# A change to a kernel

A Trainium2 kernel in raw Bass for eight cores. Each change is traced through the code before it is run; then its result is given, and at the end why.

## The inputs

From the reference program:

~~~python
D_MODEL = 1024
BATCH = 16
SEQ = 2048
DEPTH = 1
CHUNK = 64
SC_W = D_MODEL
SC_K = 3
RG_W = 1280
RG_HEADS = 16
RG_HEAD_DIM = RG_W // RG_HEADS
RG_K = 4
LRU_C = 8.0
EPS = 1e-6
P_IN = 4 * SC_W + 2 * RG_W + 2 * D_MODEL
kernel_name = "hybrid_shortconv_rglru_gated_merge_block"
def setup_inputs(seed: int = 0) -> dict:
    key = jax.random.key(seed)
    ks = jax.random.split(key, 24)
    f32 = jnp.float32
    L, D = DEPTH, D_MODEL
    nrm = lambda k, shp, sc: jax.random.normal(k, shp, f32) * sc
    u = jax.random.uniform(ks[15], (L, RG_W), f32, 0.9, 0.999)
    s_l = u ** (1.0 / LRU_C)
    rg_lambda = jnp.log(s_l) - jnp.log1p(-s_l)
    return {
        "x": nrm(ks[0], (BATCH, SEQ, D), 1.0),
        "c": nrm(ks[1], (BATCH, D), 1.0),
        "w_ada": nrm(ks[2], (L, D, 3 * D), 0.5 * D ** -0.5),
        "b_ada": nrm(ks[3], (L, 3 * D), 0.02),
        "g_norm": 1.0 + nrm(ks[4], (L, D), 0.02),
        "w_in": nrm(ks[5], (L, D, P_IN), D ** -0.5),
        "sc_conv_w": nrm(ks[6], (L, SC_K, SC_W), SC_K ** -0.5),
        "sc_conv_b": nrm(ks[7], (L, SC_W), 0.02),
        "sc_w_out": nrm(ks[8], (L, SC_W, D), SC_W ** -0.5),
        "rg_conv_w": nrm(ks[9], (L, RG_K, RG_W), RG_K ** -0.5),
        "rg_conv_b": nrm(ks[10], (L, RG_W), 0.02),
        "rg_w_a": nrm(ks[11], (L, RG_HEADS, RG_HEAD_DIM, RG_HEAD_DIM), RG_HEAD_DIM ** -0.5),
        "rg_b_a": nrm(ks[12], (L, RG_W), 0.02),
        "rg_w_x": nrm(ks[13], (L, RG_HEADS, RG_HEAD_DIM, RG_HEAD_DIM), RG_HEAD_DIM ** -0.5),
        "rg_b_x": nrm(ks[14], (L, RG_W), 0.02),
        "rg_lambda": rg_lambda,
        "rg_w_out": nrm(ks[16], (L, RG_W, D), RG_W ** -0.5),
        "b_merge": nrm(ks[17], (L, 2, D), 0.02),
        "w_out": nrm(ks[18], (L, D, D), D ** -0.5),
        "g_final": 1.0 + nrm(ks[19], (D,), 0.02),
    }
~~~

## The kernel

This version passes the check below. Parts that the changes do not touch are left out, as marked.

~~~python
import numpy as np
import concourse.bass as bass
import concourse.mybir as mybir
from concourse.bass_utils import run_bass_kernel_spmd
F32 = mybir.dt.float32
BF16 = mybir.dt.bfloat16
AF = mybir.ActivationFunctionType
ALU = mybir.AluOpType
ENGS = ("pe", "act", "dve", "pool", "sp")
NCORES = 8
D = 1024
SEQ = 2048
TT = 512
NT = 8
RGW = 1280
NRC = 10
HD = 80
EPS = 1e-6
NSLOT = 5
LATE = tuple(range(8))
NSHARE = 6
WOUT_AT = ("M", 0, 2)
LEND5 = [("A", 0, j) for j in range(8)]
LEND6 = [("A", 0, j) for j in range(8)] + [("R", 0, q) for q in range(5)]
LEND7 = LEND6
SLACK = 30.0
PAD = 16
X1_AT = 2
KAT = 2
class Buf:
    __slots__ = ("name", "w", "r", "dsem")
    def __init__(self, name):
        self.name = name
        self.w = None
        self.r = []
        self.dsem = None
class Op:
    __slots__ = ("idx", "e", "fn", "raw", "order", "dur", "lat", "nbytes", "dsem", "pos", "fin", "due", "first")
    def __init__(self, idx, e, fn, dur, lat, nbytes, dsem):
        self.idx, self.e, self.fn, self.dur, self.lat, self.nbytes, self.dsem = idx, e, fn, dur, lat, nbytes, dsem
        self.raw, self.order = set(), set()
        self.pos = None
        self.fin = None
        self.due = None
        self.first = False
class Sched:
    def __init__(self, nc):
        self.nc = nc
        self.ops = []
        self.semobj = {}
        for e in ENGS:
            self.semobj["s_" + e] = nc.alloc_semaphore("s_" + e)
        self.nbuf = 0
    def buf(self, name=None):
        self.nbuf += 1
        return Buf(f"{name or 'b'}_{self.nbuf}")
    def _record(self, e, fn, reads, writes, dur, lat, nbytes=0, dsem=None):
        o = Op(len(self.ops), e, fn, dur, lat, nbytes, dsem)
        self.ops.append(o)
        for b in reads:
# ... lines 61 to 74 left out
        return o
    def op(self, e, fn, reads=(), writes=(), dur=0.7, lat=0.08):
        for b in writes:
            if b.name.startswith("bank") and e == "pe" and b.w is not None and self.ops[b.w].e == "pe" and not b.r and b not in reads:
                raise AssertionError(f"PSUM {b.name} re-allocated before its consumers were emitted")
        return self._record(e, fn, reads, writes, dur, lat)
    def dma(self, e, fn, reads=(), writes=(), track=None, nbytes=1 << 20, first=False):
        tb = track or (writes[0] if writes else reads[0])
        if tb.dsem is None:
            tb.dsem = {}
        if e not in tb.dsem:
            tb.dsem[e] = f"d_{tb.name}_{e}"
            self.semobj[tb.dsem[e]] = self.nc.alloc_semaphore(tb.dsem[e])
        o = self._record(e, fn, reads, writes, 0.35 if e == "sp" else 0.8, 1.5, nbytes, tb.dsem[e])
        o.first = first
        return o
# ... lines 91 to 174 left out
    def emit(self, last=()):
# ... lines 176 to 179 left out
        for e in ENGS:
            for i in streams[e]:
                o = ops[i]
                if o.dsem is not None:
                    count[o.dsem] = count.get(o.dsem, 0) + 16
                    o.pos = (o.dsem, count[o.dsem])
                else:
# ... lines 187 to 189 left out
        def run(e):
            def body(engine):
                seen = {}
                def need(tokens):
                    want = {}
                    for sem, val in tokens:
                        if seen.get(sem, 0) < val and want.get(sem, 0) < val:
                            want[sem] = val
                    for sem, val in want.items():
                        seen[sem] = val
                        engine.wait_ge(sched.semobj[sem], val)
                for i in streams[e]:
                    o = ops[i]
                    need([ops[d].pos for d in sorted(o.raw)]
                         + [ops[d].pos for d in sorted(o.order) if e != "pe" or ops[d].e != e])
                    o.fn(engine).then_inc(sched.semobj[o.pos[0]], 16 if o.dsem is not None else 1)
                if e == "sp":
                    need([o.pos for o in last])
            return body
        with self.nc.Block() as block:
            block.tensor(run("pe"))
            block.scalar(run("act"))
            block.vector(run("dve"))
            block.gpsimd(run("pool"))
            block.sync(run("sp"))
OFF_B, OFF_C, OFF_V, OFF_G, OFF_RV, OFF_RG, OFF_MA, OFF_MB = 0, 1024, 2048, 3072, 4096, 5376, 6656, 7680
MCOLS = 34 * 128
RUN = 2048
MROW = MCOLS * RUN // 4096
def piece_columns():
    pcs = []
    for j in range(8):
        pcs.append([OFF_C + 128 * j, OFF_V + 128 * j, OFF_G + 128 * j, OFF_B + 128 * j])
    for q in range(5):
        pcs.append([OFF_RV + 128 * (2 * q), OFF_RG + 128 * (2 * q),
                    OFF_RV + 128 * (2 * q + 1), OFF_RG + 128 * (2 * q + 1)])
    return pcs
P_A0, P_R0, P_M0, NPIECE = 0, 8, 13, 21
def gate_pairs():
    pairs = []
    for j in range(NRC):
        heads = set(range((128 * j) // HD, (128 * j + 127) // HD + 1))
        ins = set()
        for h in heads:
            for d in range(HD * h, HD * h + HD):
                ins.add(d // 128)
        for i in sorted(ins):
            pairs.append((j, i))
    return pairs
GPAIRS = gate_pairs()
NGP = len(GPAIRS)
C_SCW, C_SCB, C_RGW, C_RGB, C_RBA, C_RBX, C_LAM, C_BM, C_GN, C_BADA = 0, 24, 32, 72, 82, 92, 102, 112, 128, 136
NCST = 168
H0 = ("P0 P1 P2 P3 A0 T0 T1 B0 T2 T3 a0 b0 A1 B1 a1 b1 R0 R1 A2 B2 a2 b2 A3 B3 R2 G0 a3 b3 R3 G1 R4 G2 A4 B4 R5 G3 a4 b4 R6 G4 "
      "A5 B5 R7 G5 a5 b5 R8 G6 A6 B6 R9 G7 A7 B7 G8 G9")
H2 = ("r0 r1 Z0 r2 Z1 Y0 g0 r3 Y1 g1 r4 Z2 g2 Y2 r5 Z3 g3 r6 Y3 g4 Z4 r7 g5 Y4 r8 Z5 g6 Y5 r9 Z6 g7 P0 P1 Y6 g8 V0 Z7 P2 g9 V1 P3 Y7 "
      "L0 a6 O0 T0 L1 b6 O1 T1 L2 a7 O2 T2 L3 O3 T3 b7")
MIXR = ("R0 R1 Z0 Y0 R2 Z1 G0 R3 Y1 G1 R4 Z2 G2 Y2 R5 Z3 G3 R6 Y3 G4 Z4 R7 G5 Y4 R8 Z5 G6 Y5 R9 Z6 G7 P0 P1 Y6 G8 Z7 P2 G9 P3 Y7")
MIXA = "A0 B0 L0 A1 B1 L1 O0 A2 B2 T0 L2 O1 A3 T1 B3 L3 O2 A4 B4 T2 O3 A5 B5 T3 A6 B6 A7 B7"
LAST = "Z0 Y0 Z1 Y1 Z2 Y2 Z3 Y3 Z4 Y4 Z5 Y5 Z6 Y6 Z7 L0 L1 Y7 O0 L2 O1 L3 O2 O3"
def program():
    p = [("P", 0, s) for s in range(4)]
    for q in range(4):
        p += [("ADA", q), ("T", 0, q)]
        if q == KAT:
            p += [("K", k) for k in range(q + 1)]
        elif q > KAT:
            p += [("K", q)]
    p += [("PRM",)]
    def add(text, i, im, ip):
        for word in text.split():
            k, j = word[0], int(word[1:])
            if k == "V":
                p.append(("GATE", j))
                continue
            t = im if k in "ZYLO" else ip if k in "PT" else 1 if k in "rgab" else i
            if t < NT:
                p.append((k.upper(), t, j))
    add(H0, 0, 0, 1)
    add(H2, 0, 0, 2)
    for i in range(2, NT):
        add(MIXR, i, i - 1, i + 1)
        add(MIXA, i, i - 1, i + 1)
    add(LAST, NT, NT - 1, NT)
    return p
def piece_of(it):
    k = it[0]
    if k == "ADA":
        return ("ada", it[1])
    if k == "K":
        return ("A", 0, 0)
    if k == "GATE":
        return ("gt", it[1])
    if k == "R":
        return ("R", it[1], it[2] // 2)
    if k in "AB":
        return ("A", 0 if it[1] == 1 and it[2] < NSHARE else it[1], it[2])
    if k in "ZY":
        return ("M", it[1], it[2])
    return None
def build_nc():
    nc = bass.Bass("TRN2", target_bir_lowering=False)
    x_d = nc.dram_tensor("x", [NT * TT, D], F32, kind="ExternalInput").ap()
    wall_d = nc.dram_tensor("wall", [P_M0, 128, 4096 // RUN, RUN + PAD], F32, kind="ExternalInput").ap()
    wm_d = nc.dram_tensor("wm", [8, 128, 4096 // RUN, MROW + PAD], F32, kind="ExternalInput").ap()
    wada_d = nc.dram_tensor("wada", [6, 128, 4096 // RUN, RUN + PAD], F32, kind="ExternalInput").ap()
    wout_d = nc.dram_tensor("wout", [128, 8192 // RUN, RUN + PAD], F32, kind="ExternalInput").ap()
    wg_d = nc.dram_tensor("wg", [128, 4, NGP * 64 + PAD], F32, kind="ExternalInput").ap()
    cst_d = nc.dram_tensor("cst", [128, NCST], F32, kind="ExternalInput").ap()
    rows_d = nc.dram_tensor("rows", [128, 2048], F32, kind="ExternalInput").ap()
    ct_d = nc.dram_tensor("ct", [128, 16], F32, kind="ExternalInput").ap()
    out_d = nc.dram_tensor("out", [NT * TT, D], F32, kind="ExternalOutput").ap()
    wsc_d = nc.dram_tensor("wsc", [NPIECE, 128, MCOLS], BF16, kind="Internal").ap()
    S = Sched(nc)
    def sb(shape, dtype, name):
        return nc.alloc_sbuf_tensor(f"{name}_s", list(shape), dtype)
    def sbs(n, shape, dtype, name):
        return [sb(shape, dtype, f"{name}{k}") for k in range(n)], [S.buf(f"{name}{k}") for k in range(n)]
    ring, ringB = sbs(NSLOT, [128, MCOLS], BF16, "ring")
    wout = sb([128, 8, 1024], BF16, "wout"); woutB = S.buf("wout")
    wg = sb([128, 2, NGP, 128], BF16, "wg"); wgB = S.buf("wg")
    hT, hTB = sbs(2, [128, 8, TT], BF16, "hT")
    hTB = [[S.buf(f"hT{h}q{q}") for q in range(4)] for h in range(2)]
    NXB = 3
    xbuf, xbufB = sbs(NXB, [128, D], F32, "xb")
    gatebc = sb([128, 2, D], F32, "gatebc"); gatebcB = S.buf("gatebc")
    gfin = sb([128, D], F32, "gfin"); gfinB = S.buf("gfin")
    slr = gfin[:].bitcast(BF16)
    pbuf, pbufB = sbs(2, [128, 2 + TT], F32, "pbuf")
    ubuf, ubufB = sbs(2, [128, TT], F32, "ubuf")
    gbuf, gbufB = sbs(2, [128, TT], F32, "gbuf")
    pa_0 = sb([128, 8, TT], BF16, "pa"); paB_0 = [S.buf(f"pa{j}") for j in range(8)]
    pa_1 = ring[NSLOT - 1][:, 0:8 * TT].rearrange("p (k t) -> p k t", k=8); paB_1 = [S.buf(f"pb{j}") for j in range(8)]
    prg = sb([128, 2, NRC, TT], BF16, "prg"); prgB = [[S.buf(f"prg{h}{j}") for j in range(NRC)] for h in range(2)]
    rbuf, rbufB = sbs(2, [128, 3 + TT], F32, "rbuf")
    vbuf = sb([128, 4, TT], F32, "vbuf"); vbufB = [S.buf(f"vbuf{k}") for k in range(4)]
    vb, vbB = sbs(4, [128, TT], BF16, "vb")
    NSG = 6
    sgb = sb([128, NSG, TT], F32, "sgb"); sgbB = [S.buf(f"sgb{k}") for k in range(NSG)]
    NG = 3
    trb, trbB = sbs(NG, [128, TT], F32, "trb")
    tib, tibB = sbs(NG, [128, TT], F32, "tib")
    ab, abB = sbs(NG, [128, TT], F32, "ab")
    merged = sb([128, 8, TT], BF16, "merged"); mergedB = [S.buf(f"mg{j}") for j in range(8)]
    xn1 = merged[:].rearrange("p k t -> p (k t)").rearrange("p (s d) -> p s d", s=4)
    xn_at = {}
    def xn_of(i):
        if i == 1:
            return [xn1[:, s, :] for s in range(4)], [mergedB[2 * s:2 * s + 2] for s in range(4)]
        ks = [(xn_at.setdefault(i, r_ctr[0]) + s) % NSG for s in range(4)]
        return [sgb[:, k, :].bitcast(BF16) for k in ks], [[sgbB[k]] for k in ks]
    ident = sb([128, 128], BF16, "ident"); identB = S.buf("ident")
    identf = vbuf[:, 0, 0:128]
    ones = vbuf[:, 0, 128:256]
    junkB = vbufB[0]
    mhalf = sb([128, 1], F32, "mhalf"); constB = S.buf("const")
    cst = sb([128, NCST], F32, "cst"); cstB = S.buf("cst")
    ctt = sb([128, 16], F32, "ctt"); cttB = S.buf("ctt")
    prm = sb([128, 128], F32, "prm"); prmB = S.buf("prm")
    Q_SCW, Q_SCB, Q_RBA, Q_RBX, Q_CL, Q_HCL, Q_BM, Q_G, Q_SH, Q_C16 = 0, 24, 32, 42, 52, 62, 72, 88, 104, 120
    adaB = [S.buf(f"ada{q}") for q in range(4)]
    slb = sb([128, 8, 2], BF16, "slb"); slB = S.buf("sl")
    slt = sb([128, 16], F32, "slt")
    tmpc = sb([128, 40], F32, "tmpc"); tmpcB = S.buf("tmpc")
    ss = sb([128, 32], F32, "ss")
    haloA = sb([128, 8, 2], F32, "haloA"); haloAB = [S.buf(f"hA{j}") for j in range(8)]
    haloR = sb([128, NRC, 3], F32, "haloR"); haloRB = [S.buf(f"hR{j}") for j in range(NRC)]
    hst = sb([128, NRC], F32, "hst"); hstB = [S.buf(f"hs{j}") for j in range(NRC)]
    stat = sb([128, 16], F32, "stat"); statB = [S.buf(f"st{k}") for k in range(16)]
    NBK = 7
    banks = [nc.alloc_psum_tensor(f"bank{k}", [128, TT], F32) for k in range(NBK)]
    bankB = [S.buf(f"bank{k}") for k in range(NBK)]
    pst = nc.alloc_psum_tensor("pst", [128, 2, TT], BF16); pstB = S.buf("pst")
    bctr = [0]
    def nb():
        k = bctr[0] % NBK
        bctr[0] += 1
        return banks[k], bankB[k]
    MM = 0.213
    T_PS = {0: 0.5, 1: 0.59, 2: 0.88}
    T_SB = {0: 0.53, 1: 0.63, 2: 0.9}
    def act(fn, reads, writes, nap=0, psum=False, dur=None):
        S.op("act", fn, reads=reads, writes=writes, dur=dur or (T_PS if psum else T_SB)[nap], lat=0.18)
    def dve(fn, reads, writes, dur=0.69):
        S.op("dve", fn, reads=reads, writes=writes, dur=dur - 0.08 if dur > 0.6 else dur, lat=0.14)
    def pool(fn, reads, writes, dur=0.3):
        S.op("pool", fn, reads=reads, writes=writes, dur=dur)
# ... lines 377 to 380 left out
        key = piece_of(it)
# ... lines 382 to 389 left out
    slots += [prg[:, 1, :, :].rearrange("p j t -> p (j t)")[:, 0:4096], merged[:].rearrange("p k t -> p (k t)"),
              gatebc[:].rearrange("p b n -> p (b n)").bitcast(BF16)]
    lentB = [S.buf(f"lent{k}") for k in range(3)]
    slotB += [[lentB[0]] + prgB[1], [lentB[1]] + mergedB, [lentB[2]]]
    ring_state = {"next": 0, "free": [0, 1, 2, 3, 5, 7], "where": {}}
    lend_to = {5: LEND5, 6: LEND6, 7: LEND7}
    wscB = [S.buf(f"wsc{p}") for p in range(NPIECE)]
    to_save = {}
    before_piece = {}
    def piece_id(key):
        return {"R": P_R0, "A": P_A0, "M": P_M0}[key[0]] + key[2]
    def ncols(key):
        return MCOLS if key[0] == "M" else 4096
    def pump():
        while ring_state["next"] < len(order) and ring_state["free"]:
            key = order[ring_state["next"]]
            fit = [k for k in ring_state["free"] if k < NSLOT or key in lend_to[k]]
# ... lines 407 to 413 left out
            dst = slots[slot][:, 0:nco]
            late = key[0] == "M" and key[2] in LATE
            if key[0] in ("ada", "gt") or key[1] == 0 or (late and key[1] == 1):
                if key[0] in ("ada", "gt"):
                    src = wada_d[key[1] + (4 if key[0] == "gt" else 0)][:, :, 0:RUN]
                elif key[0] == "M":
                    src = wm_d[key[2]][:, :, 0:MROW]
                else:
                    src = wall_d[piece_id(key)][:, :, 0:RUN]
                if key[0] not in ("ada", "gt") and not (late and key[1] == 0):
                    to_save[key] = piece_id(key)
                S.dma("pool", (lambda e, dst=dst, src=src: e.dma_start(out=dst.rearrange("p (a n) -> p a n", a=4096 // RUN), in_=src)),
                      writes=slotB[slot], nbytes=2 << 20)
            else:
                p = piece_id(key)
                S.dma("sp", (lambda e, dst=dst, p=p, nco=nco: e.dma_start(out=dst, in_=wsc_d[p][:, 0:nco])),
                      reads=[wscB[p]], writes=slotB[slot])
            ring_state["where"][key] = slot
            ring_state["next"] += 1
    def get(key):
        slot = ring_state["where"][key]
        if key in to_save:
            p = to_save.pop(key)
            nco = ncols(key)
            S.dma("sp", lambda e: e.dma_start(out=wsc_d[p][:, 0:nco], in_=slots[slot][:, 0:nco]), reads=[slotB[slot][0]],
                  writes=[wscB[p]], track=wscB[p])
        return slots[slot], slotB[slot][0]
    def used(key):
        uses[key] -= 1
        if uses[key] == 0:
            ring_state["free"].append(ring_state["where"].pop(key))
            pump()
    xb_ctr = [0]
    st_ctr = [0]
    def next_xb():
        k = xb_ctr[0] % NXB
        xb_ctr[0] += 1
        return xbuf[k], xbufB[k]
    def next_stat():
        k = st_ctr[0] % 16
        st_ctr[0] += 1
        return k, statB[k]
    def load_x(i, s):
        xb, xbB = next_xb()
        r0 = i * TT + s * 128
        S.dma("sp", lambda e: e.dma_start(out=xb[:], in_=x_d[r0:r0 + 128, :]), writes=[xbB], nbytes=1 << 19)
        return xb, xbB
    def rstd_of(src, srcB, dump, dumpB):
        col, colB = next_stat()
        st = stat[:, col:col + 1]
        act(lambda e: e.activation(out=dump, in_=src, func=AF.Square, accum_out=st), srcB, dumpB + [colB], dur=1.25)
        dve(lambda e: e.tensor_scalar(out=st, in0=st, scalar1=1.0 / D, scalar2=EPS, op0=ALU.mult, op1=ALU.add), [colB], [colB], 0.16)
        pool(lambda e: e.tensor_tensor(out=st, in0=st, in1=mhalf[:], op=ALU.pow), [colB, constB], [colB], 1.0)
        return st, colB
    x1f = prg[:, 0, 0:8, :].rearrange("p j t -> p (j t)").bitcast(F32)
    def it_P(i, s):
        if i == 1:
            if s < 2:
                xb, xbB = x1f[:, s * D:s * D + D], prgB[0][4 * s:4 * s + 4]
            else:
                xb, xbB = vbuf[:, 2 * s - 4:2 * s - 2, :].rearrange("p k t -> p (k t)"), vbufB[2 * s - 4:2 * s - 2]
            r0 = i * TT + s * 128
            S.dma("sp", lambda e: e.dma_start(out=xb, in_=x_d[r0:r0 + 128, :]), reads=[adaB[X1_AT]], writes=xbB, track=xbB[0],
                  nbytes=1 << 19)
        else:
            xb, xbB = load_x(i, s)
            xb, xbB = xb[:], [xbB]
        xn_, xnB = xn_of(i)
        assert i < 2 or sgown[(xn_at[i] + s) % NSG] in gdone
        st, colB = rstd_of(xb, xbB + (hTB[0] if i == 1 else []), xn_[s], xnB[s])
        dve(lambda e: e.tensor_scalar(out=xn_[s], in0=xb, scalar1=st, scalar2=None, op0=ALU.mult), xbB + [colB], xnB[s], 0.75)
    def it_T(i, q):
        b = i // 4
        h = i % 2
        def tr(e):
            for kl in range(2):
                kc = 2 * q + kl
                for s in range(4):
                    ins = e.transpose(out=pst[:, kl, s * 128:(s + 1) * 128], in_=xn_[s][:, kc * 128:(kc + 1) * 128], identity=ident[:])
            return ins
        xn_, xnB = xn_of(i)
        S.op("pe", tr, reads=[b for s in range(4) for b in xnB[s]] + [identB], writes=[pstB], dur=0.9, lat=0.25)
        for kl in range(2):
            kc = 2 * q + kl
            act((lambda e, kl=kl, kc=kc: e.activation(out=hT[h][:, kc, :], in_=pst[:, kl, :], func=AF.Identity,
                                                      scale=prm[:, Q_G + 8 * b + kc:Q_G + 8 * b + kc + 1],
                                                      bias=prm[:, Q_SH + 8 * b + kc:Q_SH + 8 * b + kc + 1])),
                [pstB, adaB[q]], [hTB[h][q]], 2, True)
    def zmm(i, key, off, stride):
        w, wB = get(key)
        h = i % 2
        bk, bkB = nb()
        def f(e):
            for kc in range(8):
                o = kc * stride + off
                ins = e.matmul(bk[:, :], lhsT=w[:, o:o + 128], rhs=hT[h][:, kc, :], start=(kc == 0), stop=(kc == 7))
            return ins
        S.op("pe", f, reads=[wB] + hTB[h], writes=[bkB], dur=8 * MM, lat=0.25)
        return bk, bkB
    split = []
    def it_K(q):
        key = ("A", 0, 0)
        w, wB = get(key)
        if q == 0:
            split.extend(nb() for _ in range(4))
        for c, (bk, bkB) in enumerate(split):
            def f(e, c=c, bk=bk):
                for kc in (2 * q, 2 * q + 1):
                    o = kc * 512 + c * 128
                    ins = e.matmul(bk[:, :], lhsT=w[:, o:o + 128], rhs=hT[0][:, kc, :], start=(kc == 0), stop=(kc == 7))
                return ins
            S.op("pe", f, reads=[wB, hTB[0][q]] + ([bkB] if q else []), writes=[bkB], dur=2 * MM, lat=0.25)
        used(key)
    a_ctr = [0]
    def it_A(i, j):
        key = piece_of(("A", i, j))
        k = a_ctr[0] % 2
        a_ctr[0] += 1
        pb, pbB, ub, ubB, gb, gbB = pbuf[k], pbufB[k], ubuf[k], ubufB[k], gbuf[k], gbufB[k]
        w0 = prm[:, Q_SCW + 3 * j + 0:Q_SCW + 3 * j + 1]
        w1 = prm[:, Q_SCW + 3 * j + 1:Q_SCW + 3 * j + 2]
        w2 = prm[:, Q_SCW + 3 * j + 2:Q_SCW + 3 * j + 3]
        bia = prm[:, Q_SCB + j:Q_SCB + j + 1]
        bc, bcB = split[0] if (i, j) == (0, 0) else zmm(i, key, 0, 512)
        bv, bvB = split[1] if (i, j) == (0, 0) else zmm(i, key, 128, 512)
        used(key)
        act(lambda e: e.activation(out=pb[:, 2:2 + TT], in_=bc[:, :], func=AF.Copy), [bcB], [pbB], 0, True)
        pool(lambda e: e.tensor_copy(out=pb[:, 0:2], in_=haloA[:, j, :]), [haloAB[j]], [pbB])
        dve(lambda e: e.tensor_tensor(out=pb[:, 2:2 + TT], in0=bv[:, :], in1=pb[:, 2:2 + TT], op=ALU.mult), [bvB, pbB], [pbB])
        pool(lambda e: e.tensor_copy(out=haloA[:, j, :], in_=pb[:, TT:TT + 2]), [pbB], [haloAB[j]])
        act(lambda e: e.activation(out=ub[:], in_=pb[:, 2:2 + TT], func=AF.Identity, scale=w2, bias=bia), [pbB, prmB], [ubB], 2)
        dve(lambda e: e.scalar_tensor_tensor(out=ub[:], in0=pb[:, 1:1 + TT], scalar=w1, in1=ub[:], op0=ALU.mult, op1=ALU.add),
            [pbB, ubB, prmB], [ubB], 0.76)
        dve(lambda e: e.scalar_tensor_tensor(out=ub[:], in0=pb[:, 0:TT], scalar=w0, in1=ub[:], op0=ALU.mult, op1=ALU.add),
            [pbB, ubB, prmB], [ubB], 0.76)
    def it_B(i, j):
        key = piece_of(("A", i, j))
        k = (a_ctr[0] - 1) % 2
        ub, ubB, gb, gbB = ubuf[k], ubufB[k], gbuf[k], gbufB[k]
        bg, bgB = split[2] if (i, j) == (0, 0) else zmm(i, key, 256, 512)
        bb, bbB = split[3] if (i, j) == (0, 0) else zmm(i, key, 384, 512)
        used(key)
        act(lambda e: e.activation(out=gb[:], in_=bg[:, :], func=AF.Tanh, scale=0.5), [bgB], [gbB], 0, True)
        dve(lambda e: e.scalar_tensor_tensor(out=gb[:], in0=gb[:], scalar=1.0, in1=bg[:, :], op0=ALU.add, op1=ALU.mult),
            [gbB, bgB], [gbB])
        dve(lambda e: e.tensor_tensor(out=ub[:], in0=bb[:, :], in1=ub[:], op=ALU.mult), [bbB, ubB], [ubB])
        pa, paB = (pa_1, paB_1) if i == 1 else (pa_0, paB_0)
        dve(lambda e: e.tensor_tensor(out=pa[:, j, :], in0=ub[:], in1=gb[:], op=ALU.mult), [ubB, gbB], [paB[j]])
    r_ctr = [0]
    rstate = {}
    owner = {}
    sgown = {}
    gdone = set()
    def it_R(i, j):
        key = piece_of(("R", i, j))
# ... lines 569 to 574 left out
        vb_, vbB_ = vb[k], vbB[k]
        sg_, sgB_ = sgb[:, n % NSG, :], sgbB[n % NSG]
        brv, brvB = zmm(i, key, ci * 128, 512)
        brg, brgB = zmm(i, key, ci * 128 + 128, 512)
        used(key)
        rstate[(i, j)] = (v_, vB_, vb_, vbB_, sg_, sgB_, k)
        owner[k] = (i, j)
        sgown[n % NSG] = (i, j)
        w0, w1, w2, w3 = [cst[:, C_RGW + 4 * j + t:C_RGW + 4 * j + t + 1] for t in range(4)]
        bia = cst[:, C_RGB + j:C_RGB + j + 1]
        act(lambda e: e.activation(out=rb_[:, 3:3 + TT], in_=brv[:, :], func=AF.Copy), [brvB], [rbB_], 0, True)
        act(lambda e: e.activation(out=v_, in_=brv[:, :], func=AF.Identity, scale=w3, bias=bia), [brvB, cstB], [vB_], 2, True)
        pool(lambda e: e.tensor_copy(out=rb_[:, 0:3], in_=haloR[:, j, :]), [haloRB[j]], [rbB_])
        act(lambda e: e.activation(out=sg_, in_=brg[:, :], func=AF.Tanh, scale=0.5), [brgB], [sgB_], 0, True)
        for t, w in ((2, w2), (1, w1), (0, w0)):
            dve((lambda e, t=t, w=w: e.scalar_tensor_tensor(out=v_, in0=rb_[:, t:t + TT], scalar=w, in1=v_, op0=ALU.mult, op1=ALU.add)),
                [rbB_, vB_, cstB], [vB_], 0.76)
        act(lambda e: e.activation(out=vb_[:], in_=v_, func=AF.Copy), [vB_], [vbB_])
        pool(lambda e: e.tensor_copy(out=haloR[:, j, :], in_=rb_[:, TT:TT + 3]), [rbB_], [haloRB[j]])
        dve(lambda e: e.scalar_tensor_tensor(out=sg_, in0=sg_, scalar=1.0, in1=brg[:, :], op0=ALU.add, op1=ALU.mult),
# ... lines 595 to 597 left out
    def it_G(i, j):
# ... lines 599 to 602 left out
        a_, aB_ = ab[n], abB[n]
        prs = [(gi, ii) for gi, (jj, ii) in enumerate(GPAIRS) if jj == j]
        reads = [wgB] + [rstate[(i, ii)][3] for _, ii in prs]
        rhs_l = [rstate[(i, ii)][2] for _, ii in prs]
        assert all(owner[rstate[(i, ii)][6]] == (i, ii) for _, ii in prs)
        bks = []
        for g in range(2):
            bk, bkB = nb()
            bks.append((bk, bkB))
            def f(e, g=g, bk=bk):
                for t, (gi, ii) in enumerate(prs):
                    ins = e.matmul(bk[:, :], lhsT=wg[:, g, gi, :], rhs=rhs_l[t][:], start=(t == 0), stop=(t == len(prs) - 1))
                return ins
            S.op("pe", f, reads=reads, writes=[bkB], dur=len(prs) * MM, lat=0.25)
# ... lines 617 to 631 left out
            def roots(e):
                e.activation(out=t0[:], in_=t0[:], func=AF.Sqrt, scale=-1.0 / 16, bias=prm[:, Q_C16:Q_C16 + 1])
                return e.activation(out=tr_[:], in_=tr_[:], func=AF.Sqrt, scale=-1.0 / 16, bias=prm[:, Q_C16:Q_C16 + 1])
# ... lines 635 to 637 left out
    def g_tail(i, j):
        sg_, sgB_ = rstate[(i, j)][4:6]
        assert owner[rstate[(i, j)][6]] == (i, j)
        tr_, trB_, ti_, tiB_, a_, aB_ = gstate.pop((i, j))
        gdone.add((i, j))
        h = i % 2
        dve(lambda e: e.tensor_tensor(out=ti_[:], in0=ti_[:], in1=tr_[:], op=ALU.mult), [tiB_, trB_], [tiB_])
        dve(lambda e: e.tensor_tensor_scan(out=tr_[:], data0=a_[:], data1=ti_[:], initial=hst[:, j:j + 1], op0=ALU.mult, op1=ALU.add),
            [aB_, tiB_, hstB[j], trB_], [trB_], 1.29)
        pool(lambda e: e.tensor_copy(out=hst[:, j:j + 1], in_=tr_[:, TT - 1:TT]), [trB_], [hstB[j]])
        dve(lambda e: e.tensor_tensor(out=prg[:, h, j, :], in0=tr_[:], in1=sg_, op=ALU.mult), [trB_, sgB_], [prgB[h][j]] + ([lentB[0]] if i == 1 else []))
    def it_ZM(i, j):
        key = ("M", i, j)
        k = j % 2
        ga_, gaB_, gb_, gbB_ = ubuf[k], ubufB[k], gbuf[k], gbufB[k]
        bma, bmaB = zmm(i, key, 0, 384)
        bmb, bmbB = zmm(i, key, 128, 384)
        used(key)
        act(lambda e: e.activation(out=ga_[:], in_=bma[:, :], func=AF.Tanh, scale=0.5, bias=prm[:, Q_BM + j:Q_BM + j + 1]),
            [bmaB, prmB], [gaB_], 1, True)
        act(lambda e: e.activation(out=gb_[:], in_=bmb[:, :], func=AF.Tanh, scale=0.5, bias=prm[:, Q_BM + 8 + j:Q_BM + 8 + j + 1]),
            [bmbB, prmB], [gbB_], 1, True)
    def it_YM(i, j):
        key = ("M", i, j)
# ... lines 662 to 664 left out
        w, wB = get(key)
        pa, paB = (pa_1, paB_1) if i == 1 else (pa_0, paB_0)
        bya, byaB = nb()
        def fa(e):
            for kc in range(8):
                o = kc * 384 + 256
                ins = e.matmul(bya[:, :], lhsT=w[:, o:o + 128], rhs=pa[:, kc, :], start=(kc == 0), stop=(kc == 7))
            return ins
        S.op("pe", fa, reads=[wB] + paB, writes=[byaB], dur=8 * MM, lat=0.25)
        byb, bybB = nb()
        def fb(e):
            for kc in range(NRC):
                o = 3072 + kc * 128
                ins = e.matmul(byb[:, :], lhsT=w[:, o:o + 128], rhs=prg[:, h, kc, :], start=(kc == 0), stop=(kc == NRC - 1))
            return ins
# ... lines 680 to 692 left out
    def it_OL(i, s):
        ol_state[(i, s)] = load_x(i, s)
    def it_O(i, s):
# ... lines 696 to 704 left out
        r0 = i * TT + s * 128
        xb, xbB = ol_state.pop((i, s))
        def mm(bk, bkB, hh, lo, hi):
            def f(e):
                for kc in range(lo, hi):
                    ins = e.matmul(bk[:, :], lhsT=merged[:, kc, s * 128:(s + 1) * 128], rhs=wout[:, kc, hh * 512:(hh + 1) * 512],
                                   start=(kc == 0), stop=(kc == 7))
                return ins
            S.op("pe", f, reads=[woutB] + mergedB[lo:hi] + ([bkB] if lo else []), writes=[bkB], dur=(hi - lo) * MM, lat=0.25)
        def gated(bk, bkB, hh):
            dve(lambda e: e.tensor_tensor(out=t1[:, hh * 512:(hh + 1) * 512], in0=bk[:, :],
                                          in1=gatebc[:, b, hh * 512:(hh + 1) * 512], op=ALU.mult), [bkB, gatebcB], [t1B[hh]])
        def add_half(hh):
            c = slice(hh * 512, hh * 512 + 512)
            if s < 3:
                pool(lambda e: e.tensor_tensor(out=t1[:, c], in0=t1[:, c], in1=xb[:, c], op=ALU.add), [t1B[hh], xbB], [t1B[hh]], 1.27)
            else:
                dve(lambda e: e.tensor_tensor(out=t1[:, c], in0=t1[:, c], in1=xb[:, c], op=ALU.add), [t1B[hh], xbB], [t1B[hh]])
# ... lines 723 to 730 left out
        if last and s < 2:
            if s == 0:
                for ss_ in range(2):
                    for hh in range(2):
                        bk, bkB = ol_state["early"][(ss_, hh)]
                        def f(e, bk=bk, ss_=ss_, hh=hh):
                            for kc in range(7):
                                ins = e.matmul(bk[:, :], lhsT=merged[:, kc, ss_ * 128:(ss_ + 1) * 128],
                                               rhs=wout[:, kc, hh * 512:(hh + 1) * 512], start=(kc == 0), stop=False)
                            return ins
# ... lines 741 to 770 left out
        st, colB = rstd_of(t1, t1B, xb[:].bitcast(BF16)[:, 0:D], [xbB])
# ... lines 772 to 774 left out
    def prologue():
# ... lines 776 to 781 left out
        def mk_const(e):
            e.memset(mhalf[:], -0.5)
            return e.memset(stat[:], 0.0)
        pool(mk_const, [], [constB] + statB)
        dve(lambda e: e.memset(ones, 1.0), [junkB], [junkB], 0.2)
        act(lambda e: e.activation(out=slt[:], in_=ctt[:], func=AF.Tanh, scale=0.5), [cttB], [slB], dur=1.5)
        dve(lambda e: e.scalar_tensor_tensor(out=slt[:], in0=slt[:], scalar=1.0, in1=ctt[:], op0=ALU.add, op1=ALU.mult),
            [slB, cttB], [slB], 0.2)
        dve(lambda e: e.tensor_scalar(out=slt[:], in0=slt[:], scalar1=0.5, scalar2=None, op0=ALU.mult), [slB], [slB], 0.2)
        dve(lambda e: e.tensor_copy(out=slb[:].rearrange("p k b -> p (k b)"), in_=slt[:]), [slB], [slB], 0.2)
        def mk_slrep(e):
            for b in range(2):
                for kc in range(8):
                    m = (b * 8 + kc) * 128
                    ins = e.tensor_scalar(out=slr[:, m:m + 128], in0=ones, scalar1=slt[:, kc * 2 + b:kc * 2 + b + 1],
                                          scalar2=None, op0=ALU.mult)
            return ins
        dve(mk_slrep, [slB, junkB], [gfinB], 3.8)
    def it_PRM():
        def mk_prm1(e):
            e.tensor_scalar(out=prm[:, Q_SCW:Q_SCW + 32], in0=cst[:, C_SCW:C_SCW + 32], scalar1=0.5, scalar2=None, op0=ALU.mult)
            e.tensor_scalar(out=prm[:, Q_RBA:Q_RBA + 20], in0=cst[:, C_RBA:C_RBA + 20], scalar1=0.5, scalar2=None, op0=ALU.mult)
            e.tensor_scalar(out=prm[:, Q_BM:Q_BM + 16], in0=cst[:, C_BM:C_BM + 16], scalar1=0.5, scalar2=None, op0=ALU.mult)
            return e.memset(prm[:, Q_C16:Q_C16 + 1], 1.0 / 16)
        dve(mk_prm1, [cstB], [prmB], 0.6)
        act(lambda e: e.activation(out=tmpc[:, 0:10], in_=cst[:, C_LAM:C_LAM + 10], func=AF.Abs), [cstB], [tmpcB], dur=0.2)
        act(lambda e: e.activation(out=tmpc[:, 10:20], in_=tmpc[:, 0:10], func=AF.Exp, scale=-1.0), [tmpcB], [tmpcB], dur=1.5)
        act(lambda e: e.activation(out=tmpc[:, 20:30], in_=tmpc[:, 10:20], func=AF.Ln, bias=1.0), [tmpcB], [tmpcB], dur=1.5)
        dve(lambda e: e.tensor_scalar(out=tmpc[:, 30:40], in0=cst[:, C_LAM:C_LAM + 10], scalar1=-1.0, scalar2=0.0,
                                      op0=ALU.mult, op1=ALU.max), [cstB, tmpcB], [tmpcB], 0.2)
        dve(lambda e: e.tensor_tensor(out=tmpc[:, 30:40], in0=tmpc[:, 30:40], in1=tmpc[:, 20:30], op=ALU.add), [tmpcB], [tmpcB], 0.2)
        def mk_cl2(e):
            e.tensor_scalar(out=prm[:, Q_CL:Q_CL + 10], in0=tmpc[:, 30:40], scalar1=-8.0, scalar2=None, op0=ALU.mult)
            return e.tensor_scalar(out=prm[:, Q_HCL:Q_HCL + 10], in0=tmpc[:, 30:40], scalar1=-4.0, scalar2=None, op0=ALU.mult)
        dve(mk_cl2, [tmpcB], [prmB], 0.35)
    def it_ADA(q):
        key = ("ada", q)
        w, wB = get(key)
        bk, bkB = nb()
        def f(e):
            for m in range(4):
                for kc in range(8):
                    ins = e.matmul(bk[:, m * 2:m * 2 + 2], lhsT=w[:, kc * 512 + m * 128:kc * 512 + m * 128 + 128],
                                   rhs=slb[:, kc, :], start=(kc == 0), stop=(kc == 7))
            return ins
        S.op("pe", f, reads=[wB, slB], writes=[bkB], dur=1.2, lat=0.25)
        used(key)
        dve(lambda e: e.tensor_tensor(out=ss[:, 8 * q:8 * q + 8], in0=bk[:, 0:8], in1=cst[:, C_BADA + 8 * q:C_BADA + 8 * q + 8],
                                      op=ALU.add), [bkB, cstB], [adaB[q]], 0.2)
        def mk_gsh(e):
            for b in range(2):
                e.scalar_tensor_tensor(out=prm[:, Q_G + 8 * b + 2 * q:Q_G + 8 * b + 2 * q + 2], in0=ss[:, 8 * q + 4 + b:8 * q + 8:2],
                                       scalar=1.0, in1=cst[:, C_GN + 2 * q:C_GN + 2 * q + 2], op0=ALU.add, op1=ALU.mult)
                ins = e.tensor_copy(out=prm[:, Q_SH + 8 * b + 2 * q:Q_SH + 8 * b + 2 * q + 2], in_=ss[:, 8 * q + b:8 * q + 4:2])
            return ins
        dve(mk_gsh, [adaB[q], cstB], [adaB[q]], 0.6)
    gate_state = {}
    def it_GATE(pc):
        if pc == 0:
            xb, xbB = next_xb()
            S.dma("sp", lambda e: e.dma_start(out=xb[:], in_=rows_d[:, 1024:2048]), writes=[xbB], nbytes=1 << 19)
            gate_state["row"] = (xb, xbB)
        xb, xbB = gate_state["row"]
        key = ("gt", pc)
        w, wB = get(key)
        for b in range(2):
            bk, bkB = nb()
            def mm_gate(e, b=b, bk=bk):
                for kc in range(8):
                    m = (b * 8 + kc) * 128
                    ins = e.matmul(bk[:, :], lhsT=slr[:, m:m + 128], rhs=w[:, kc * 512:(kc + 1) * 512], start=(kc == 0), stop=(kc == 7))
                return ins
            S.op("pe", mm_gate, reads=[gfinB, wB], writes=[bkB], dur=8 * MM, lat=0.25)
            dve((lambda e, bk=bk, b=b: e.tensor_tensor(out=gatebc[:, b, pc * 512:(pc + 1) * 512], in0=bk[:, :],
                                                       in1=xb[:, pc * 512:(pc + 1) * 512], op=ALU.add)), [bkB, xbB], [gatebcB, lentB[2]])
        used(key)
        if pc == 1:
            dve(lambda e: e.tensor_scalar(out=gatebc[:].rearrange("p b n -> p (b n)"), in0=gatebc[:].rearrange("p b n -> p (b n)"),
                                          scalar1=0.5, scalar2=None, op0=ALU.mult), [gatebcB], [gatebcB], 1.2)
            S.dma("sp", lambda e: e.dma_start(out=gfin[:], in_=rows_d[:, 0:1024]), writes=[gfinB], nbytes=1 << 19)
    items = {"P": it_P, "T": it_T, "A": it_A, "B": it_B, "R": it_R, "G": it_G, "Z": it_ZM, "Y": it_YM, "L": it_OL, "O": it_O,
             "PRM": it_PRM, "K": it_K, "ADA": it_ADA, "GATE": it_GATE}
    before_piece[("R", 0, 1)] = [lambda: S.dma("pool", lambda e: e.dma_start(
        out=wg[:].rearrange("p a g e -> p (a g e)").rearrange("p (a n) -> p a n", a=4), in_=wg_d[:, :, 0:NGP * 64]), writes=[wgB],
        nbytes=3 << 20)]
    before_piece[WOUT_AT] = [lambda: S.dma("pool", lambda e: e.dma_start(out=wout[:].rearrange("p k n -> p (k n)").rearrange("p (a n) -> p a n", n=RUN), in_=wout_d[:, :, 0:RUN]), writes=[woutB],
                                             nbytes=4 << 20)]
    prologue()
    pump()
    for it in prog:
        if it[0] == "R" and it[1] % 4 == 0 and it[2] == 0:
            def zero_r(e):
                e.memset(haloR[:].rearrange("p j k -> p (j k)"), 0.0)
                return e.memset(hst[:], 0.0)
            dve(zero_r, [], haloRB + hstB, 0.15)
        if it[0] == "A" and it[1] % 4 == 0 and it[2] == 0:
            dve(lambda e: e.memset(haloA[:].rearrange("p j k -> p (j k)"), 0.0), [], haloAB, 0.1)
        items[it[0]](*it[1:])
# ... lines 880 to 882 left out
    S.emit(last=stores)
    return nc
def _pieces(w):
    K, N = w.shape
    kc = K // 128
    a = w.reshape(kc, 128, N // 512, 512)
    return np.ascontiguousarray(a.transpose(2, 1, 0, 3)).reshape(N // 512, 128, kc * 512)
def _host_layout(inp):
# ... lines 891 to 898 left out
        for kc in range(8):
# ... lines 900 to 903 left out
        for kc in range(NRC):
# ... lines 905 to 913 left out
    wg = np.zeros((128, 2, NGP, 128), f)
    for g, key in enumerate(["rg_w_a", "rg_w_x"]):
        wh = np.asarray(inp[key][0], f)
        full = np.zeros((RGW, RGW), f)
        for h in range(16):
            full[HD * h:HD * h + HD, HD * h:HD * h + HD] = wh[h]
        for gi, (j, i) in enumerate(GPAIRS):
            wg[:, g, gi, :] = full[128 * i:128 * i + 128, 128 * j:128 * j + 128]
    wg = wg.reshape(128, 2 * NGP * 128)
# ... lines 923 to 937 left out
    def padded(a, run):
        lead = a.shape[:-1]
        a = a.reshape(*lead, a.shape[-1] // run, run)
        out = np.zeros((*lead, a.shape[-2], run + PAD), f)
        out[..., :run] = a
        return out
    return dict(wall=padded(wall, RUN), wm=padded(wm, MROW), wada=padded(wada, RUN), wout=padded(wout, RUN),
                wg=padded(wg, NGP * 64), cst=cst, rows=rows)
_NC_CACHE = {}
# ... lines 947 to 954 left out
    for core in range(NCORES):
# ... lines 956 to 966 left out
~~~

## The check

Each version is built for the chip and then run in the instruction-level simulator with its race detector on. The run must end, and the outputs must be finite and agree with the reference within bounds. A version can fail by a data race, a semaphore race, a deadlock, NaN or inf, wrong values, a read of memory that it has not written, or a refusal by the build. The simulator fills memory that was never written with NaN and refuses most reads of bytes that still belong to an earlier tile.

## Change 1, to the kernel above

~~~diff
--- before.py
+++ after.py
@@ -24,9 +24,8 @@
 LEND6 = [("A", 0, j) for j in range(8)] + [("R", 0, q) for q in range(5)]
 LEND7 = LEND6
 SLACK = 30.0
+HOLD = 7
 PAD = 16
-X1_AT = 2
-KAT = 2
 class Buf:
     __slots__ = ("name", "w", "r", "dsem")
     def __init__(self, name):
@@ -240,7 +239,7 @@
 NGP = len(GPAIRS)
 C_SCW, C_SCB, C_RGW, C_RGB, C_RBA, C_RBX, C_LAM, C_BM, C_GN, C_BADA = 0, 24, 32, 72, 82, 92, 102, 112, 128, 136
 NCST = 168
-H0 = ("P0 P1 P2 P3 A0 T0 T1 B0 T2 T3 a0 b0 A1 B1 a1 b1 R0 R1 A2 B2 a2 b2 A3 B3 R2 G0 a3 b3 R3 G1 R4 G2 A4 B4 R5 G3 a4 b4 R6 G4 "
+H0 = ("P0 P1 P2 P3 T0 T1 T2 T3 A0 B0 a0 b0 A1 B1 a1 b1 R0 R1 A2 B2 a2 b2 A3 B3 R2 G0 a3 b3 R3 G1 R4 G2 A4 B4 R5 G3 a4 b4 R6 G4 "
       "A5 B5 R7 G5 a5 b5 R8 G6 A6 B6 R9 G7 A7 B7 G8 G9")
 H2 = ("r0 r1 Z0 r2 Z1 Y0 g0 r3 Y1 g1 r4 Z2 g2 Y2 r5 Z3 g3 r6 Y3 g4 Z4 r7 g5 Y4 r8 Z5 g6 Y5 r9 Z6 g7 P0 P1 Y6 g8 V0 Z7 P2 g9 V1 P3 Y7 "
       "L0 a6 O0 T0 L1 b6 O1 T1 L2 a7 O2 T2 L3 O3 T3 b7")
@@ -251,10 +250,6 @@
     p = [("P", 0, s) for s in range(4)]
     for q in range(4):
         p += [("ADA", q), ("T", 0, q)]
-        if q == KAT:
-            p += [("K", k) for k in range(q + 1)]
-        elif q > KAT:
-            p += [("K", q)]
     p += [("PRM",)]
     def add(text, i, im, ip):
         for word in text.split():
@@ -276,8 +271,6 @@
     k = it[0]
     if k == "ADA":
         return ("ada", it[1])
-    if k == "K":
-        return ("A", 0, 0)
     if k == "GATE":
         return ("gt", it[1])
     if k == "R":
@@ -309,7 +302,7 @@
     wout = sb([128, 8, 1024], BF16, "wout"); woutB = S.buf("wout")
     wg = sb([128, 2, NGP, 128], BF16, "wg"); wgB = S.buf("wg")
     hT, hTB = sbs(2, [128, 8, TT], BF16, "hT")
-    hTB = [[S.buf(f"hT{h}q{q}") for q in range(4)] for h in range(2)]
+    hTB = [[S.buf(f"hT{h}k{k}") for k in range(8)] for h in range(2)]
     NXB = 3
     xbuf, xbufB = sbs(NXB, [128, D], F32, "xb")
     gatebc = sb([128, 2, D], F32, "gatebc"); gatebcB = S.buf("gatebc")
@@ -456,7 +449,8 @@
     def load_x(i, s):
         xb, xbB = next_xb()
         r0 = i * TT + s * 128
-        S.dma("sp", lambda e: e.dma_start(out=xb[:], in_=x_d[r0:r0 + 128, :]), writes=[xbB], nbytes=1 << 19)
+        S.dma("sp", lambda e: e.dma_start(out=xb[:], in_=x_d[r0:r0 + 128, :]), reads=[prgB[0][HOLD]] if i == 2 else [],
+              writes=[xbB], track=xbB, nbytes=1 << 19)
         return xb, xbB
     def rstd_of(src, srcB, dump, dumpB):
         col, colB = next_stat()
@@ -473,32 +467,49 @@
             else:
                 xb, xbB = vbuf[:, 2 * s - 4:2 * s - 2, :].rearrange("p k t -> p (k t)"), vbufB[2 * s - 4:2 * s - 2]
             r0 = i * TT + s * 128
-            S.dma("sp", lambda e: e.dma_start(out=xb, in_=x_d[r0:r0 + 128, :]), reads=[adaB[X1_AT]], writes=xbB, track=xbB[0],
+            S.dma("sp", lambda e: e.dma_start(out=xb, in_=x_d[r0:r0 + 128, :]), writes=xbB, track=xbB[0],
                   nbytes=1 << 19)
+        elif i == 0 and s == 3:
+            xb, xbB = sgb[:, 4:6, :].rearrange("p k t -> p (k t)"), sgbB[4:6]
+            S.dma("sp", lambda e: e.dma_start(out=xb, in_=x_d[384:512, :]), writes=xbB, track=xbB[0], nbytes=1 << 19)
         else:
             xb, xbB = load_x(i, s)
             xb, xbB = xb[:], [xbB]
         xn_, xnB = xn_of(i)
         assert i < 2 or sgown[(xn_at[i] + s) % NSG] in gdone
-        st, colB = rstd_of(xb, xbB + (hTB[0] if i == 1 else []), xn_[s], xnB[s])
+        st, colB = rstd_of(xb, xbB, xn_[s], xnB[s])
         dve(lambda e: e.tensor_scalar(out=xn_[s], in0=xb, scalar1=st, scalar2=None, op0=ALU.mult), xbB + [colB], xnB[s], 0.75)
     def it_T(i, q):
         b = i // 4
         h = i % 2
-        def tr(e):
-            for kl in range(2):
-                kc = 2 * q + kl
+        xn_, xnB = xn_of(i)
+        xnR = [b for s in range(4) for b in xnB[s]] + [identB]
+        if i < 2:
+            bk, bkB = nb()
+            ps = [(pst[:, 0, :], pstB), (bk[:, 0:TT // 2].bitcast(BF16), bkB)]
+        else:
+            ps = [(pst[:, 0, :], pstB), (pst[:, 1, :], pstB)]
+        def tr(e, kls):
+            for kl in kls:
                 for s in range(4):
-                    ins = e.transpose(out=pst[:, kl, s * 128:(s + 1) * 128], in_=xn_[s][:, kc * 128:(kc + 1) * 128], identity=ident[:])
+                    ins = e.transpose(out=ps[kl][0][:, s * 128:(s + 1) * 128],
+                                      in_=xn_[s][:, (2 * q + kl) * 128:(2 * q + kl + 1) * 128], identity=ident[:])
             return ins
-        xn_, xnB = xn_of(i)
-        S.op("pe", tr, reads=[b for s in range(4) for b in xnB[s]] + [identB], writes=[pstB], dur=0.9, lat=0.25)
+        for kls in ([(0,), (1,)] if i < 2 else [(0, 1)]):
+            S.op("pe", (lambda e, kls=kls: tr(e, kls)), reads=xnR, writes=[ps[kls[0]][1]], dur=0.45 * len(kls), lat=0.25)
         for kl in range(2):
             kc = 2 * q + kl
-            act((lambda e, kl=kl, kc=kc: e.activation(out=hT[h][:, kc, :], in_=pst[:, kl, :], func=AF.Identity,
-                                                      scale=prm[:, Q_G + 8 * b + kc:Q_G + 8 * b + kc + 1],
-                                                      bias=prm[:, Q_SH + 8 * b + kc:Q_SH + 8 * b + kc + 1])),
-                [pstB, adaB[q]], [hTB[h][q]], 2, True)
+            src, srcB = ps[kl]
+            gsc = prm[:, Q_G + 8 * b + kc:Q_G + 8 * b + kc + 1]
+            gsh = prm[:, Q_SH + 8 * b + kc:Q_SH + 8 * b + kc + 1]
+            if i < 2 and kl:
+                dve((lambda e, src=src, kc=kc, gsc=gsc, gsh=gsh: e.tensor_scalar(out=hT[h][:, kc, :], in0=src, scalar1=gsc,
+                                                                                 scalar2=gsh, op0=ALU.mult, op1=ALU.add)),
+                    [srcB, adaB[q]], [hTB[h][kc]])
+            else:
+                act((lambda e, src=src, kc=kc, gsc=gsc, gsh=gsh: e.activation(out=hT[h][:, kc, :], in_=src, func=AF.Identity,
+                                                                              scale=gsc, bias=gsh)),
+                    [srcB, adaB[q]], [hTB[h][kc]], 2, True)
     def zmm(i, key, off, stride):
         w, wB = get(key)
         h = i % 2
@@ -510,20 +521,6 @@
             return ins
         S.op("pe", f, reads=[wB] + hTB[h], writes=[bkB], dur=8 * MM, lat=0.25)
         return bk, bkB
-    split = []
-    def it_K(q):
-        key = ("A", 0, 0)
-        w, wB = get(key)
-        if q == 0:
-            split.extend(nb() for _ in range(4))
-        for c, (bk, bkB) in enumerate(split):
-            def f(e, c=c, bk=bk):
-                for kc in (2 * q, 2 * q + 1):
-                    o = kc * 512 + c * 128
-                    ins = e.matmul(bk[:, :], lhsT=w[:, o:o + 128], rhs=hT[0][:, kc, :], start=(kc == 0), stop=(kc == 7))
-                return ins
-            S.op("pe", f, reads=[wB, hTB[0][q]] + ([bkB] if q else []), writes=[bkB], dur=2 * MM, lat=0.25)
-        used(key)
     a_ctr = [0]
     def it_A(i, j):
         key = piece_of(("A", i, j))
@@ -534,8 +531,8 @@
         w1 = prm[:, Q_SCW + 3 * j + 1:Q_SCW + 3 * j + 2]
         w2 = prm[:, Q_SCW + 3 * j + 2:Q_SCW + 3 * j + 3]
         bia = prm[:, Q_SCB + j:Q_SCB + j + 1]
-        bc, bcB = split[0] if (i, j) == (0, 0) else zmm(i, key, 0, 512)
-        bv, bvB = split[1] if (i, j) == (0, 0) else zmm(i, key, 128, 512)
+        bc, bcB = zmm(i, key, 0, 512)
+        bv, bvB = zmm(i, key, 128, 512)
         used(key)
         act(lambda e: e.activation(out=pb[:, 2:2 + TT], in_=bc[:, :], func=AF.Copy), [bcB], [pbB], 0, True)
         pool(lambda e: e.tensor_copy(out=pb[:, 0:2], in_=haloA[:, j, :]), [haloAB[j]], [pbB])
@@ -550,8 +547,8 @@
         key = piece_of(("A", i, j))
         k = (a_ctr[0] - 1) % 2
         ub, ubB, gb, gbB = ubuf[k], ubufB[k], gbuf[k], gbufB[k]
-        bg, bgB = split[2] if (i, j) == (0, 0) else zmm(i, key, 256, 512)
-        bb, bbB = split[3] if (i, j) == (0, 0) else zmm(i, key, 384, 512)
+        bg, bgB = zmm(i, key, 256, 512)
+        bb, bbB = zmm(i, key, 384, 512)
         used(key)
         act(lambda e: e.activation(out=gb[:], in_=bg[:, :], func=AF.Tanh, scale=0.5), [bgB], [gbB], 0, True)
         dve(lambda e: e.scalar_tensor_tensor(out=gb[:], in0=gb[:], scalar=1.0, in1=bg[:, :], op0=ALU.add, op1=ALU.mult),
@@ -839,7 +836,8 @@
     def it_GATE(pc):
         if pc == 0:
             xb, xbB = next_xb()
-            S.dma("sp", lambda e: e.dma_start(out=xb[:], in_=rows_d[:, 1024:2048]), writes=[xbB], nbytes=1 << 19)
+            S.dma("sp", lambda e: e.dma_start(out=xb[:], in_=rows_d[:, 1024:2048]), reads=[prgB[0][HOLD]], writes=[xbB],
+                  track=xbB, nbytes=1 << 19)
             gate_state["row"] = (xb, xbB)
         xb, xbB = gate_state["row"]
         key = ("gt", pc)
@@ -860,7 +858,7 @@
                                           scalar1=0.5, scalar2=None, op0=ALU.mult), [gatebcB], [gatebcB], 1.2)
             S.dma("sp", lambda e: e.dma_start(out=gfin[:], in_=rows_d[:, 0:1024]), writes=[gfinB], nbytes=1 << 19)
     items = {"P": it_P, "T": it_T, "A": it_A, "B": it_B, "R": it_R, "G": it_G, "Z": it_ZM, "Y": it_YM, "L": it_OL, "O": it_O,
-             "PRM": it_PRM, "K": it_K, "ADA": it_ADA, "GATE": it_GATE}
+             "PRM": it_PRM, "ADA": it_ADA, "GATE": it_GATE}
     before_piece[("R", 0, 1)] = [lambda: S.dma("pool", lambda e: e.dma_start(
         out=wg[:].rearrange("p a g e -> p (a g e)").rearrange("p (a n) -> p a n", a=4), in_=wg_d[:, :, 0:NGP * 64]), writes=[wgB],
         nbytes=3 << 20)]
~~~

### Trace

1. The diff, hunk by hunk.
- Constants: `HOLD = 7` added, `X1_AT` and `KAT` removed.
- `H0`: T0..T3 of tile 1 now come before A0 and B0 of tile 0.
- `program`, `piece_of`, `items`: the K items go.
- `hTB`: 8 Bufs per half, one per kc, instead of 4.
- `load_x`: tile 2 loads read `prgB[0][7]`; `track=xbB`.
- `it_P`: tile 1 loads lose `adaB[X1_AT]`; P(0,3) loads into `sgb[:, 4:6, :]`; `rstd_of` loses `hTB[0]`.
- `it_T`: for i<2, kl=1 transposes into an `nb()` bank viewed as bf16 and DVE evacuates it; kl=0 stays in `pst[:, 0, :]` on ACT.
- `it_K`, `split` removed; `it_A` and `it_B` always call `zmm`.
- `it_GATE`: the row load reads `prgB[0][7]`, `track=xbB`.

2. Bank rotation, NBK=7. Before H0, for q=0..3: ADA0 bank 0, T(0,0) bank 1, ADA1 2, T(0,1) 3, ADA2 4, T(0,2) 5, ADA3 6, T(0,3) 0. Then T(1,0..3) take 1, 2, 3, 4, and A(0,0) takes 5 and 6. This assumes the unprinted part of `prologue` takes no bank. Can the assertion in `S.op` fire? It needs a PE-written bank with empty `b.r`. Each T bank gets its DVE reader `[srcB, adaB[q]]` recorded inside the same `it_T`, and each ADA bank its `dve` read of `bk[:, 0:8]`. `pstB` is named "pst_…" and is outside the check. The assertion stays quiet.

3. Legality of the new operands. `bk[:, 0:TT // 2]` is 256 fp32, 1024 bytes, seen as 512 bf16, the shape of `pst[:, 0, :]`. Transpose outputs are `s*128:(s+1)*128`, byte offsets 0, 256, 512, 768, unit step, even length. The Trainium skill, "PSUM — Partial Sum Buffer", states that transposes write the input dtype, that such aligned pairs land at their own addresses, and that VectorE may read PSUM at any dtype with at most one tensor input there. The new `tensor_scalar` has one PSUM input `src`, two fp32 pointer scalars of one dtype from `prm` in SBUF, and a bf16 SBUF output. It computes src·gsc + gsh, as Identity did with scale and bias. All four s blocks are written before the read, so the 512 columns are covered. Legal, with the same value.

4. Written-bits after bf16 transposes in an accumulation bank. Could a later group add onto stale data? `zmm` opens with `start=(kc == 0)` over `bk[:, :]`. ADA opens each of its four groups with `start=(kc == 0)` and finishes each before the next. Every reuse overwrites first.

5. Bank collisions in `it_T`. For i<2, ACT reads `pst[:, 0, :]` while DVE reads `bk`, a different PSUM tensor of a full 2 KiB. The PE write of kl=1 goes to `bk`, not to the bank ACT reads. The next q writes `pst` with `writes=[pstB]` after the ACT reader of `pstB`. For i≥2, `kls=(0, 1)` is one op on `pstB`, and both readers are ACT. `_record` is partly left out. The printed lines show both accesses declared on the right Buf, and no two engines are left undeclared on one bank.

6. `hTB` indices. `it_T` writes `hTB[h][kc]`, kc=0..7 (q=0 gives 0,1; q=3 gives 6,7). `zmm` reads `[wB] + hTB[h]`, all eight. The only per-q reader, `hTB[0][q]`, lived in `it_K` and is gone. `gsc` and `gsh` columns 2q, 2q+1 are written by `mk_gsh` under `adaB[q]`, which both evacuations read. The local comprehension `b for s ... for b in xnB[s]` has its own scope, so `b = i // 4` survives. For i=0 `xn_of` was already called in `it_P`, so `xn_at` is fixed at 0.

7. P(0,3) in `sgb[:, 4:6, :]`. For i=0, `ks` = 0,1,2,3, so xn uses sgb slots 0..3 and slots 4, 5 are free: 2×512 fp32 = 1024 = D. The DMA writes `sgbB[4:6]`. The Square and the scaling both read `xbB`. The later writer, R with n%6 = 4 or 5, declares `[sgB_]`, which orders it after those readers. `track=sgbB[4]` allocates one more DMA semaphore, used once with value 16. Rows 384:512 equal i*TT + 3*128. `xb_ctr` now advances 3 times for tile 0 instead of 4. That shifts the rotation phase only.

8. Does the shifted phase clobber a live `xbuf`? In H2 the allocation order is P0, P1, V0, P2, P3, L0..L3, taking n, n+1, n+2, n+3, n+4, … mod 3. The gate row holds n+2 until V1. P2 reuses P0's buffer and P3 comes after V1 on P1's. L0 takes the row buffer after V1 is recorded. The relative pattern does not depend on n, so no buffer is lost.

9. The removed waits on tile 1. `adaB[2]` guarded no bytes: the destinations are `x1f` under `prgB[0][0:8]` and `vbuf` under `vbufB`. Is `vbuf[:, 0, :]` still needed early? `identf` and `ones` live there under `junkB = vbufB[0]`. `mk_slrep` reads `[slB, junkB]`, and P(1,2) writes `vbufB[0:2]`, so the load follows it. The lines that build `ident` from `identf` are left out. The Square of tile 1 dumps into `xn1`, a view of `merged`, under `mergedB`. Slot 6 aliases `merged`, but the initial free list `[0, 1, 2, 3, 5, 7]` lacks it, and a later load writes `slotB` = `lentB[1]` + `mergedB`, after the T(1,q) readers. The release point of slot 6 is left out. T(1,·) moved earlier in H0. `hTB[0]` as a read of the Square was a delay; neither operand touches `hT[0]`.

10. The `HOLD` reads: can they form a cycle? Dependencies point to earlier recorded ops. At P(2,0) in H2 the last writer of `prgB[0][7]` is `g_tail(0,7)` from H0, or at worst the P(1,1) load. For L(2,·) it is `g_tail(2,7)` in MIXR of i=2. The next writers, tiles 2 and 4, are recorded later and gain a write-after-read edge on a DMA that needs nothing from them. Ordering within the streams comes from `schedule`, which is left out. The graph handed to it is acyclic. `track=xbB` names the same semaphore as `writes[0]` did.

11. Removal of K. Uses of `("A", 0, 0)` drop from 8 to 4: A0, B0, a0, b0. The counting via `piece_of` is partly left out, but K vanishes from both `program` and `piece_of`. Is the piece resident at A0? The order is ada0..ada3, then A(0,0). It fits lent slot 5 or 7, or a ring slot freed by `used(("ada", q))`, all before H0. A(0,0) now runs eight matmuls per bank with start at kc=0, offsets 0, 128, 256, 384 at stride 512, as `it_K` used `c * 128`. The waits that leave with K, on `wB` and `hTB[0][q]`, return inside `zmm`.

12. Weighing. No printed line gives a certain fault. The remaining possibilities are a builder objection to a bf16 transpose into a bitcast fp32 bank, an early tile 1 load meeting an undeclared reader of `identf`, and a schedule effect in unseen code. The riskiest new access is the DVE read of the bitcast bank beside ACT on `pst`. It is closed by `writes=[ps[kls[0]][1]]` and `[srcB, adaB[q]]` on separate banks. The version is expected to pass.

Verdict before the run: it passes the check (chance of passing: 80 in 100).

### Result

The version passed the check. It also gave the right result on a Trainium2 chip.

## Why change 1 passed

A near version failed with a data race:

~~~text
PsumBankConflict: PSUM bank conflict (core 0): Activation READ(pst) and the earlier PE WRITE(pst) both use PSUM bank 7, partitions 0-31, and nothing orders them: the earlier instruction is PE instruction #40 and engine Activation is only synchronized with PE instructions through #36.
Prior Instruction I-89 :  PE Matmult out=[dt.bfloat16@pst_set+896:[[1024, 128], [1, 128]]] in=[dt.bfloat16@ident_s_set:[[128, 128], [1, 128]], dt.bfloat16@sgb_s_set+3200:[[6144, 128], [1, 128]]] start_tensor_calc=True stop_tensor_calc=True is_transpose=True tile_size=(128, 128) tile_position=(0, 0)  update:S[s_pe]++1
[cut]
~~~

From that version to this one:

~~~diff
--- before.py
+++ after.py
@@ -353,5 +353,5 @@
     banks = [nc.alloc_psum_tensor(f"bank{k}", [128, TT], F32) for k in range(NBK)]
     bankB = [S.buf(f"bank{k}") for k in range(NBK)]
-    pst = nc.alloc_psum_tensor("pst", [128, 2, TT], BF16); pstB = [S.buf("pst0"), S.buf("pst1")]
+    pst = nc.alloc_psum_tensor("pst", [128, 2, TT], BF16); pstB = S.buf("pst")
     bctr = [0]
     def nb():
@@ -484,21 +484,31 @@
         h = i % 2
         xn_, xnB = xn_of(i)
+        xnR = [b for s in range(4) for b in xnB[s]] + [identB]
+        if i < 2:
+            bk, bkB = nb()
+            ps = [(pst[:, 0, :], pstB), (bk[:, 0:TT // 2].bitcast(BF16), bkB)]
+        else:
+            ps = [(pst[:, 0, :], pstB), (pst[:, 1, :], pstB)]
+        def tr(e, kls):
+            for kl in kls:
+                for s in range(4):
+                    ins = e.transpose(out=ps[kl][0][:, s * 128:(s + 1) * 128],
+                                      in_=xn_[s][:, (2 * q + kl) * 128:(2 * q + kl + 1) * 128], identity=ident[:])
+            return ins
+        for kls in ([(0,), (1,)] if i < 2 else [(0, 1)]):
+            S.op("pe", (lambda e, kls=kls: tr(e, kls)), reads=xnR, writes=[ps[kls[0]][1]], dur=0.45 * len(kls), lat=0.25)
         for kl in range(2):
             kc = 2 * q + kl
-            def tr(e, kl=kl, kc=kc):
-                for s in range(4):
-                    ins = e.transpose(out=pst[:, kl, s * 128:(s + 1) * 128], in_=xn_[s][:, kc * 128:(kc + 1) * 128], identity=ident[:])
-                return ins
-            S.op("pe", tr, reads=[b for s in range(4) for b in xnB[s]] + [identB], writes=[pstB[kl]], dur=0.45, lat=0.25)
+            src, srcB = ps[kl]
             gsc = prm[:, Q_G + 8 * b + kc:Q_G + 8 * b + kc + 1]
             gsh = prm[:, Q_SH + 8 * b + kc:Q_SH + 8 * b + kc + 1]
             if i < 2 and kl:
-                dve((lambda e, kl=kl, kc=kc, gsc=gsc, gsh=gsh: e.tensor_scalar(out=hT[h][:, kc, :], in0=pst[:, kl, :], scalar1=gsc,
-                                                                               scalar2=gsh, op0=ALU.mult, op1=ALU.add)),
-                    [pstB[kl], adaB[q]], [hTB[h][kc]])
+                dve((lambda e, src=src, kc=kc, gsc=gsc, gsh=gsh: e.tensor_scalar(out=hT[h][:, kc, :], in0=src, scalar1=gsc,
+                                                                                 scalar2=gsh, op0=ALU.mult, op1=ALU.add)),
+                    [srcB, adaB[q]], [hTB[h][kc]])
             else:
-                act((lambda e, kl=kl, kc=kc, gsc=gsc, gsh=gsh: e.activation(out=hT[h][:, kc, :], in_=pst[:, kl, :], func=AF.Identity,
-                                                                            scale=gsc, bias=gsh)),
-                    [pstB[kl], adaB[q]], [hTB[h][kc]], 2, True)
+                act((lambda e, src=src, kc=kc, gsc=gsc, gsh=gsh: e.activation(out=hT[h][:, kc, :], in_=src, func=AF.Identity,
+                                                                              scale=gsc, bias=gsh)),
+                    [srcB, adaB[q]], [hTB[h][kc]], 2, True)
     def zmm(i, key, off, stride):
         w, wB = get(key)
~~~

The weakest place is `it_T`, where tiles 0 and 1 now have two engines evacuating transposes. `pst` is `[128, 2, TT]` bf16: 2×512×2 = 2048 bytes per partition, exactly one PSUM bank. The deciding rule comes from the Trainium skill, "PSUM — Partial Sum Buffer": two engines must not touch one bank and quadrant at once, even at disjoint columns, so the guard goes by bank.

The near version tracked the halves as `[S.buf("pst0"), S.buf("pst1")]`. The ACT read of half 0 then waited only for its own transposes. The message names a PE write at `pst_set+896`, which is element 512 + 3×128, the last kl=1 block. ACT was synchronized through PE #36, and that write is #40, four transposes later. The unordered reader is likely the kl=0 activation.

This version keeps the single `pstB = S.buf("pst")`. For i<2 it sends kl=1 to `bk[:, 0:TT // 2].bitcast(BF16)` under `bkB`, so PE and DVE work in another bank while ACT reads `pst`. For i≥2 the writes to `pst[:, 1, :]` remain, but `kls=(0, 1)` makes all eight transposes one op under `pstB`, and both ACT reads wait for it. Message and skill page agree; no chip run of the near version is shown.

The trace in hindsight. Step 5 decided it: separate banks for i<2, one op on `pstB` for i≥2. Steps 2, 5, 9, 10 and 11 rested on left-out lines (`prologue`, `_record`, the `ident` build and slot 6 release, `schedule`, the use counting), so the bank numbers of step 2 stay unconfirmed. The trace never computed that `pst` fills one bank, which is why the single Buf matters. The pass settles the doubts of step 12 for the emitted schedule: the build accepts the bitcast transpose target, the early tile 1 load races with no reader, and no cycle forms. The chip run gave the right result separately.

To carry over. When a change splits a PSUM evacuation between two engines or splits a PSUM dependency token, compute the bytes per partition of each target and check that regions sharing one 2 KiB bank share one token, with any two engines that read the bank also ordered against each other, or move to separate banks.
